# A change to a kernel

A Trainium2 kernel in Tile. Each change is traced through the code before it is run; then its result is given, and at the end why.

## The inputs

From the reference program:

~~~python
D_MODEL = 1024
BATCH = 1
SEQ = 2048
DEPTH = 2
N_MIXERS = 2
N_LAYERS_A = (DEPTH + 1) // 2
N_LAYERS_B = DEPTH // 2
MIX_WIDTH = D_MODEL
CONV_WIDTH = 3
CONV_GROUPS = 8
POOL_WINDOWS = (2, 4, 8, 16)
N_POOL_GROUPS = len(POOL_WINDOWS)
POOL_GROUP_DIM = MIX_WIDTH // N_POOL_GROUPS
PLE_DIM = 256
EPS = 1e-6
kernel_name = "hybrid_shortconv_pool_ple_trunk"
_drawn_inputs = setup_inputs
def setup_inputs(seed: int = 0) -> dict:
    key = jax.random.key(seed)
    ks = jax.random.split(key, 16)
    f32 = jnp.float32
    E, D, G = MIX_WIDTH, D_MODEL, POOL_GROUP_DIM
    nrm = lambda k, shape, fan_in: jax.random.normal(k, shape, f32) * (fan_in ** -0.5)
    gain = lambda k, shape: 1.0 + 0.02 * jax.random.normal(k, shape, f32)
    return {
        "x": jax.random.normal(ks[0], (BATCH, SEQ, D), f32),
        "p": jax.random.normal(ks[1], (DEPTH, BATCH, SEQ, PLE_DIM), f32),
        "norm_mix": gain(ks[2], (DEPTH, D)),
        "a_w_in": nrm(ks[3], (N_LAYERS_A, D, 4 * E), D),
        "a_w_conv": nrm(ks[4], (N_LAYERS_A, CONV_WIDTH, E), CONV_WIDTH),
        "a_w_out": nrm(ks[5], (N_LAYERS_A, E, D), E),
        "b_w_in": nrm(ks[6], (N_LAYERS_B, D, 2 * E), D),
        "b_w_grp": nrm(ks[7], (N_LAYERS_B, N_POOL_GROUPS, G, G), G),
        "b_scale": gain(ks[8], (N_LAYERS_B, E)),
        "b_w_out": nrm(ks[9], (N_LAYERS_B, E, D), E),
        "ple_norm": gain(ks[10], (DEPTH, D)),
        "ple_w_gate": nrm(ks[11], (DEPTH, D, D), D),
        "ple_w_proj": nrm(ks[12], (DEPTH, PLE_DIM, D), PLE_DIM),
        "final_norm": gain(ks[13], (D,)),
    }
def setup_inputs(seed=0):
    import zlib
    import numpy as np
    out = dict(_drawn_inputs(seed))
    spreads = {}
    factors = {'b_scale': 25.352, 'ple_norm': 29.417, 'final_norm': 7.523}
    for name, (base, spread) in spreads.items():
        noise = np.random.default_rng([zlib.crc32(name.encode()), seed]).standard_normal(out[name].shape)
        drawn = base * np.exp(spread * noise) if base else spread * noise
        out[name] = __import__('jax').numpy.asarray(drawn.astype(out[name].dtype))
    for name, factor in factors.items():
        out[name] = (out[name] * factor).astype(out[name].dtype)
    return out
~~~

## The kernel

This version passes the check below.

~~~python
from contextlib import ExitStack
import concourse.bass as bass
import concourse.tile as tile
from concourse import mybir
from concourse._compat import with_exitstack
from concourse.bass_utils import run_bass_kernel_spmd as _run
from concourse.masks import make_identity
F32 = mybir.dt.float32
F32R = mybir.dt.float32
AF = mybir.ActivationFunctionType
ALU = mybir.AluOpType
P = 128
D = 1024
S = 2048
T = 512
KT = D // P
NCH = S // T
PLE = 256
EPS = 1e-6
WINDOWS = (2, 4, 8, 16)
HALO = 15
G_MIX, G_PLE, G_FIN, C_CONV, C_SCALE, C_INV = 0, 16, 32, 40, 64, 72
NPAR = C_INV + HALO
W_AIN = 0
W_AOUT = 32
W_GATE = (40, 50)
W_BZ = 60
W_BOUT = 68
W_UT = 76
W_GRP = 84
NGRAN = 86
LOOK = 3
@with_exitstack
def trunk_kernel(ctx: ExitStack, tc: tile.TileContext, xT, pT, wts, par, out):
    nc = tc.nc
    const = ctx.enter_context(tc.tile_pool(name="const", bufs=1))
    wring = ctx.enter_context(tc.tile_pool(name="wring", bufs=5))
    wproj = ctx.enter_context(tc.tile_pool(name="wproj", bufs=1))
    rawp = ctx.enter_context(tc.tile_pool(name="rawp", bufs=3))
    acts = ctx.enter_context(tc.tile_pool(name="acts", bufs=16))
    hp = ctx.enter_context(tc.tile_pool(name="hp", bufs=16))
    wk = ctx.enter_context(tc.tile_pool(name="wk", bufs=12))
    st = ctx.enter_context(tc.tile_pool(name="st", bufs=2))
    pm = ctx.enter_context(tc.tile_pool(name="pm", bufs=6, space=bass.MemoryType.PSUM))
    pst = ctx.enter_context(tc.tile_pool(name="pst", bufs=2, space=bass.MemoryType.PSUM))
    dram = ctx.enter_context(tc.tile_pool(name="dram", bufs=1, space=bass.MemoryType.DRAM))
    def wtile(dtype=F32):
        return wk.tile([P, 528], dtype, tag="wk", name="wk")
    par_sb = const.tile([P, NPAR], F32, name="par_sb")
    nc.sync.dma_start(out=par_sb, in_=par)
    def pcol(c):
        return par_sb[:, c:c + 1]
    ident4 = const.tile([P, 4, P], F32, name="ident4")
    for b in range(4):
        make_identity(nc, ident4[:, b, :])
    ones_f = const.tile([P, 1], F32, name="ones_f")
    nc.vector.memset(ones_f, 1.0)
    ones_s = const.tile([P, P], F32, name="ones_s")
    nc.vector.memset(ones_s, 1.0)
    ones_r = const.tile([P, P], F32R, name="ones_r")
    nc.vector.tensor_copy(out=ones_r, in_=ones_s)
    nhalf = const.tile([P, 4], F32, name="nhalf")
    nc.vector.memset(nhalf, -0.5)
    uh = const.tile([P, KT, 2], F32, name="uh")
    nc.vector.memset(uh, 0.0)
    qh = const.tile([P, KT, HALO], F32, name="qh")
    nc.vector.memset(qh, 0.0)
    wcomb = [dram.tile([P, KT, P], F32, name=f"wcomb{j}", tag=f"wcomb{j}") for j in range(KT)]
    def load_granule(key):
        raw = rawp.tile([P, D], F32, tag="raw", name="raw")
        kind, idx = key
        if kind == "comb":
            nc.sync.dma_start(out=raw, in_=wcomb[idx].rearrange("p k e -> p (k e)"))
        elif kind == "p":
            nc.sync.dma_start(out=raw, in_=pT[idx])
        else:
            nc.sync.dma_start(out=raw, in_=wts[idx])
        pool, tag = {"proj": (wproj, "wproj"), "proj2": (wproj, "wproj"), "p": (wproj, "pt")}.get(kind, (wring, "w"))
        w = pool.tile([P, 2, D], F32R, tag=tag, name="w")
        nc.scalar.copy(out=w[:, 0, :], in_=raw)
        nc.vector.tensor_tensor(out=w[:, 1, :], in0=raw, in1=w[:, 0, :].bitcast(F32), op=ALU.subtract)
        return w
    order = [("proj", W_GRP)]
    for g in range(4):
        if g == 2:
            order.append(("proj2", W_GRP + 1))
        order += [("w", W_UT + 2 * g), ("w", W_UT + 2 * g + 1)]
    def gate_order(layer, ch):
        base = W_GATE[layer]
        r = [("p", layer * NCH + ch)]
        for h in range(2):
            r += [("proj2" if h else "proj", base + 8 + h)] + [("w", base + 4 * h + o) for o in range(4)]
        return r
    for ch in range(NCH):
        order += [("w", W_AIN + i) for i in range(32)]
        order += [("w", W_AOUT + i) for i in range(8)]
        order += gate_order(0, ch)
        for j in range(KT):
            order += [("comb", j), ("w", W_BZ + j)]
        order += [("w", W_BOUT + i) for i in range(8)]
        order += gate_order(1, ch)
    loaded = []
    pos = [0]
    def next_granule(key):
        while len(loaded) < len(order) and len(loaded) <= pos[0] + LOOK:
            nk = order[len(loaded)]
            if nk[0] == "proj2" and len(loaded) > pos[0]:
                break
            loaded.append(load_granule(nk))
        assert order[pos[0]] == key, (order[pos[0]], key)
        w = loaded[pos[0]]
        pos[0] += 1
        return w
    def mm(ps, w, col, act, k, first, last):
        wh, wl = w[:, 0, col:col + P], w[:, 1, col:col + P]
        ah, al = act
        nc.tensor.matmul(out=ps, lhsT=wh, rhs=ah, start=first, stop=last)
    def psum():
        return pm.tile([P, T], F32, tag="mm", name="mm")
    def dense(key, a):
        w = next_granule(key)
        ps = psum()
        for k in range(KT):
            mm(ps, w, k * P, (a[k][:, 0, :], a[k][:, 1, :]), k, k == 0, k == KT - 1)
        return ps
    def new_act():
        return acts.tile([P, 2, T], F32R, tag="act", name="act")
    def split_act(y):
        a = new_act()
        nc.scalar.copy(out=a[:, 0, :], in_=y)
        nc.vector.tensor_tensor(out=a[:, 1, :], in0=y, in1=a[:, 0, :].bitcast(F32), op=ALU.subtract)
        return a
    def split_scaled(h, gcol):
        a = new_act()
        nc.scalar.activation(out=a[:, 0, :], in_=h, func=AF.Copy, scale=pcol(gcol))
        nc.vector.scalar_tensor_tensor(out=a[:, 1, :], in0=h, scalar=pcol(gcol), in1=a[:, 0, :].bitcast(F32),
                                       op0=ALU.mult, op1=ALU.subtract)
        return a
    class Stat:
        def __init__(self):
            self.acc = st.tile([P, T], F32, tag="acc", name="acc")
            self.n = 0
        def add(self, h):
            if self.n == 0:
                nc.scalar.activation(out=self.acc, in_=h, func=AF.Square)
            else:
                sq = wtile()
                nc.scalar.activation(out=sq[:, :T], in_=h, func=AF.Square)
                nc.vector.tensor_tensor(out=self.acc, in0=self.acc, in1=sq[:, :T], op=ALU.add)
            self.n += 1
        def finish(self):
            tot = pst.tile([P, T], F32, tag="st", name="tot")
            for b in range(4):
                nc.tensor.matmul(out=tot[:, b:b + 1], lhsT=self.acc[:, b * P:(b + 1) * P], rhs=ones_f,
                                 start=True, stop=True)
            ms = st.tile([P, 4], F32, tag="ms", name="ms")
            nc.vector.tensor_scalar(out=ms, in0=tot[:, 0:4], scalar1=1.0 / D, scalar2=EPS,
                                    op0=ALU.mult, op1=ALU.add)
            r = st.tile([P, 4], F32, tag="r", name="r")
            nc.gpsimd.tensor_tensor(out=r, in0=ms, in1=nhalf, op=ALU.pow)
            rh = st.tile([P, 4], F32R, tag="rh", name="rh")
            nc.vector.tensor_copy(out=rh, in_=r)
            rl = st.tile([P, 4], F32, tag="rl", name="rl")
            nc.vector.tensor_tensor(out=rl, in0=r, in1=rh.bitcast(F32), op=ALU.subtract)
            bc = pst.tile([P, T], F32, tag="st", name="bc")
            for i, src in enumerate((rh.bitcast(F32), rl)):
                dg = st.tile([P, 4, P], F32R, tag="dg", name="dg")
                nc.vector.tensor_tensor(out=dg, in0=ident4, in1=src.unsqueeze(2).to_broadcast([P, 4, P]), op=ALU.mult)
                nc.tensor.matmul(out=bc, lhsT=ones_r, rhs=dg.rearrange("p a b -> p (a b)"),
                                 start=i == 0, stop=i == 1)
            rb = st.tile([P, T], F32, tag="rb", name="rb")
            nc.scalar.copy(out=rb, in_=bc)
            return rb
    def load_x(ch):
        hs = []
        for k in range(KT):
            h = hp.tile([P, T], F32, tag="h", name="h")
            nc.sync.dma_start(out=h, in_=xT[ch, :, k, :])
            hs.append(h)
        return hs
    def norm_in(hs):
        s = Stat()
        for k in range(KT):
            s.add(hs[k])
        rb = s.finish()
        a = []
        for k in range(KT):
            hn = wtile()
            nc.vector.scalar_tensor_tensor(out=hn[:, :T], in0=hs[k], scalar=pcol(G_MIX + k), in1=rb,
                                           op0=ALU.mult, op1=ALU.mult)
            a.append(split_act(hn[:, :T]))
        return a
    def fold(g, wg):
        u = [next_granule(("w", W_UT + 2 * g + c)) for c in range(2)]
        for half in range(2):
            sb = [hp.tile([P, 4, P], F32, tag="h", name="wc") for _ in range(2)]
            for kk in range(4):
                k = half * 4 + kk
                ps = pm.tile([P, 2, P], F32, tag="mm", name="mm")
                for c in range(2):
                    col = ((g % 2) * 2 + c) * PLE
                    mm(ps.rearrange("p a b -> p (a b)"), u[c], k * P,
                       (wg[:, 0, col:col + PLE], wg[:, 1, col:col + PLE]), c, c == 0, c == 1)
                nc.scalar.copy(out=sb[0][:, kk, :], in_=ps[:, 0, :])
                nc.vector.tensor_copy(out=sb[1][:, kk, :], in_=ps[:, 1, :])
            for i in range(2):
                nc.sync.dma_start(out=wcomb[2 * g + i][:, half * 4:half * 4 + 4, :], in_=sb[i])
    def mixer_a(ch, a):
        ys = []
        for j in range(KT):
            c_ps = dense(("w", W_AIN + 4 * j), a)
            c_sb = wtile()
            nc.scalar.copy(out=c_sb[:, :T], in_=c_ps)
            v_ps = dense(("w", W_AIN + 4 * j + 1), a)
            u = wtile()
            nc.vector.tensor_copy(out=u[:, 0:2], in_=uh[:, j, :])
            nc.vector.tensor_tensor(out=u[:, 2:2 + T], in0=v_ps, in1=c_sb[:, :T], op=ALU.mult)
            if ch + 1 < NCH:
                nc.vector.tensor_copy(out=uh[:, j, :], in_=u[:, T:T + 2])
            cv = wtile()
            nc.scalar.activation(out=cv[:, :T], in_=u[:, 0:T], func=AF.Copy, scale=pcol(C_CONV + j))
            for t in (1, 2):
                nc.vector.scalar_tensor_tensor(out=cv[:, :T], in0=u[:, t:t + T], scalar=pcol(C_CONV + 8 * t + j),
                                               in1=cv[:, :T], op0=ALU.mult, op1=ALU.add)
            z_ps = dense(("w", W_AIN + 4 * j + 2), a)
            zs = wtile()
            nc.scalar.activation(out=zs[:, :T], in_=z_ps, func=AF.Sigmoid)
            nc.vector.tensor_tensor(out=zs[:, :T], in0=z_ps, in1=zs[:, :T], op=ALU.mult)
            b_ps = dense(("w", W_AIN + 4 * j + 3), a)
            y = wtile()
            nc.vector.tensor_tensor(out=y[:, :T], in0=b_ps, in1=cv[:, :T], op=ALU.mult)
            nc.vector.tensor_tensor(out=y[:, :T], in0=y[:, :T], in1=zs[:, :T], op=ALU.mult)
            ys.append(split_act(y[:, :T]))
        return ys
    def mixer_b(ch, a, rb):
        ys = []
        for j in range(KT):
            w = WINDOWS[j // 2]
            q_ps = dense(("comb", j), a)
            q = wtile()
            nc.vector.tensor_copy(out=q[:, 0:HALO], in_=qh[:, j, :])
            nc.vector.tensor_tensor(out=q[:, HALO:HALO + T], in0=q_ps, in1=rb, op=ALU.mult)
            if ch + 1 < NCH:
                nc.vector.tensor_copy(out=qh[:, j, :], in_=q[:, T:T + HALO])
            end = HALO + T
            cur, step = q, 1
            while step < w:
                lo = HALO - (w - 2 * step)
                nxt = wtile()
                nc.vector.tensor_tensor(out=nxt[:, lo:end], in0=cur[:, lo:end], in1=cur[:, lo - step:end - step],
                                        op=ALU.add)
                cur, step = nxt, 2 * step
            d = wtile()
            lo = 0
            if ch == 0:
                lo = w - 1
                nc.vector.tensor_tensor(out=d[:, 0:lo], in0=cur[:, HALO:HALO + lo], in1=par_sb[:, C_INV:C_INV + lo],
                                        op=ALU.mult)
                nc.vector.tensor_tensor(out=d[:, 0:lo], in0=d[:, 0:lo], in1=q[:, HALO:HALO + lo], op=ALU.subtract)
            nc.vector.scalar_tensor_tensor(out=d[:, lo:T], in0=cur[:, HALO + lo:end], scalar=1.0 / w,
                                           in1=q[:, HALO + lo:end], op0=ALU.mult, op1=ALU.subtract)
            z_ps = dense(("w", W_BZ + j), a)
            z = wtile()
            nc.vector.tensor_tensor(out=z[:, :T], in0=z_ps, in1=rb, op=ALU.mult)
            sg = wtile()
            nc.scalar.activation(out=sg[:, :T], in_=z[:, :T], func=AF.Sigmoid)
            nc.vector.tensor_tensor(out=z[:, :T], in0=z[:, :T], in1=sg[:, :T], op=ALU.mult)
            nc.vector.scalar_tensor_tensor(out=d[:, :T], in0=d[:, :T], scalar=pcol(C_SCALE + j), in1=z[:, :T],
                                           op0=ALU.mult, op1=ALU.mult)
            ys.append(split_act(d[:, :T]))
        return ys
    def mixer_out(base, ys, hs, layer):
        s = Stat()
        a = []
        for k in range(KT):
            ps = dense(("w", base + k), ys)
            nc.vector.tensor_tensor(out=hs[k], in0=ps, in1=hs[k], op=ALU.add)
            a.append(split_scaled(hs[k], G_PLE + 8 * layer + k))
            s.add(hs[k])
        return a, s.finish()
    def gate(layer, ch, a, hs, rb, next_gain):
        s = Stat()
        nxt = []
        pt = next_granule(("p", layer * NCH + ch))
        base = W_GATE[layer]
        for k in range(KT):
            if k % 4 == 0:
                wp = next_granule(("proj2" if k else "proj", base + 8 + k // 4))
            g_ps = dense(("w", base + k), a)
            p_ps = psum()
            for i in range(2):
                mm(p_ps, wp, ((k % 4) * 2 + i) * P, (pt[:, 0, i * T:(i + 1) * T], pt[:, 1, i * T:(i + 1) * T]),
                   i, i == 0, i == 1)
            t = wtile()
            nc.vector.tensor_tensor(out=t[:, :T], in0=g_ps, in1=rb, op=ALU.mult)
            nc.scalar.activation(out=t[:, :T], in_=t[:, :T], func=AF.Sigmoid)
            nc.vector.tensor_tensor(out=t[:, :T], in0=p_ps, in1=t[:, :T], op=ALU.mult)
            nc.vector.tensor_tensor(out=hs[k], in0=hs[k], in1=t[:, :T], op=ALU.add)
            if next_gain is not None:
                nxt.append(split_scaled(hs[k], next_gain + k))
            s.add(hs[k])
        return nxt, s
    hs = load_x(0)
    a = norm_in(hs)
    wg = next_granule(("proj", W_GRP))
    fold(0, wg)
    fold(1, wg)
    wg = next_granule(("proj2", W_GRP + 1))
    fold(2, wg)
    fold(3, wg)
    for ch in range(NCH):
        ys = mixer_a(ch, a)
        a, rb = mixer_out(W_AOUT, ys, hs, 0)
        a, s = gate(0, ch, a, hs, rb, G_MIX + 8)
        rb = s.finish()
        ys = mixer_b(ch, a, rb)
        a, rb = mixer_out(W_BOUT, ys, hs, 1)
        if ch + 1 < NCH:
            nhs = load_x(ch + 1)
            na = norm_in(nhs)
        _, s = gate(1, ch, a, hs, rb, None)
        rb = s.finish()
        for k in range(KT):
            nc.vector.scalar_tensor_tensor(out=hs[k], in0=hs[k], scalar=pcol(G_FIN + k), in1=rb,
                                           op0=ALU.mult, op1=ALU.mult)
            nc.sync.dma_start(out=out[ch, :, k, :], in_=hs[k])
        if ch + 1 < NCH:
            hs, a = nhs, na
def kernel(x, p, norm_mix, a_w_in, a_w_conv, a_w_out, b_w_in, b_w_grp, b_scale, b_w_out,
           ple_norm, ple_w_gate, ple_w_proj, final_norm):
    import numpy as np
    import concourse.bacc as bacc
    (x, p, norm_mix, a_w_in, a_w_conv, a_w_out, b_w_in, b_w_grp, b_scale, b_w_out,
     ple_norm, ple_w_gate, ple_w_proj, final_norm) = (
        np.asarray(t) for t in (x, p, norm_mix, a_w_in, a_w_conv, a_w_out, b_w_in, b_w_grp, b_scale, b_w_out,
                                ple_norm, ple_w_gate, ple_w_proj, final_norm))
    def chunks(t, nk):
        return t.reshape(NCH, T, nk, P).transpose(0, 3, 2, 1)
    def granules(w):
        n = w.shape[1] // P
        return w.reshape(KT, P, n, P).transpose(2, 1, 0, 3).reshape(n, P, D)
    xT = chunks(x[0], KT)
    pT = np.stack([chunks(p[i, 0], 2) for i in range(2)]).reshape(2 * NCH, P, 2 * T)
    ain = granules(a_w_in[0]).reshape(4, KT, P, D)
    parts = [ain[[1, 2, 3, 0]].transpose(1, 0, 2, 3).reshape(32, P, D), granules(a_w_out[0])]
    for i in range(2):
        proj = ple_w_proj[i].reshape(2, P, 2, 4, P).transpose(2, 1, 3, 0, 4).reshape(2, P, D)
        parts += [granules(ple_w_gate[i]), proj]
    parts += [granules(b_w_in[0][:, D:]), granules(b_w_out[0])]
    parts += [b_w_in[0][:, :D].T.reshape(KT, P, D),
              b_w_grp[0].reshape(2, 2, 2, P, 256).transpose(0, 3, 1, 2, 4).reshape(2, P, D)]
    wts = np.concatenate(parts, axis=0)
    def cols(v):
        return v.reshape(-1, P).T
    inv = np.broadcast_to((1.0 / np.arange(1, HALO + 1)).astype(np.float32), (P, HALO))
    par = np.concatenate([cols(norm_mix), cols(ple_norm), cols(final_norm), cols(a_w_conv[0]), cols(b_scale[0]), inv],
                         axis=1)
    nc = bacc.Bacc("TRN2", target_bir_lowering=False, num_devices=1, dynamic_dma_scratch_size=1024)
    arrays, aps = {}, []
    for name, arr in (("xT", xT), ("pT", pT), ("wts", wts), ("par", par)):
        arr = np.ascontiguousarray(arr)
        arrays[f"in_{name}_dram"] = arr
        aps.append(nc.dram_tensor(f"in_{name}_dram", arr.shape, F32, kind="ExternalInput").ap())
    aps.append(nc.dram_tensor("out_0_dram", (NCH, P, KT, T), F32, kind="ExternalOutput").ap())
    with tile.TileContext(nc) as tc:
        trunk_kernel(tc, *aps)
    r = _run(nc, [arrays], core_ids=[0])
    o = r.results[0]["out_0_dram"]
    return np.ascontiguousarray(o.transpose(0, 3, 2, 1)).reshape(1, S, D)
~~~

## The check

Each version is built for the chip and then run in the instruction-level simulator with its race detector on. The run must end, and the outputs must be finite and agree with the reference within bounds. A version can fail by a data race, a semaphore race, a deadlock, NaN or inf, wrong values, a read of memory that it has not written, or a refusal by the build. The simulator fills memory that was never written with NaN and refuses most reads of bytes that still belong to an earlier tile. Tile gives a tile its slot at its first write; tiles of one tag take their slots in the order in which the code first writes them, while other ready work may be reordered; a deadlock over slots is found when the kernel is built.

## Change 1, to the kernel above

~~~diff
--- before.py
+++ after.py
@@ -6,7 +6,7 @@
 from concourse.bass_utils import run_bass_kernel_spmd as _run
 from concourse.masks import make_identity
 F32 = mybir.dt.float32
-F32R = mybir.dt.float32
+F32R = mybir.dt.float32r
 AF = mybir.ActivationFunctionType
 ALU = mybir.AluOpType
 P = 128
@@ -101,28 +101,36 @@
         order += gate_order(1, ch)
     loaded = []
     pos = [0]
-    def next_granule(key):
-        while len(loaded) < len(order) and len(loaded) <= pos[0] + LOOK:
+    def prefetch(upto):
+        while len(loaded) < len(order) and len(loaded) <= upto:
             nk = order[len(loaded)]
             if nk[0] == "proj2" and len(loaded) > pos[0]:
                 break
             loaded.append(load_granule(nk))
+    def next_granule(key):
+        prefetch(pos[0] + LOOK)
         assert order[pos[0]] == key, (order[pos[0]], key)
         w = loaded[pos[0]]
         pos[0] += 1
         return w
-    def mm(ps, w, col, act, k, first, last):
+    def mm(ps, w, col, act, first, last):
         wh, wl = w[:, 0, col:col + P], w[:, 1, col:col + P]
         ah, al = act
-        nc.tensor.matmul(out=ps, lhsT=wh, rhs=ah, start=first, stop=last)
-    def psum():
-        return pm.tile([P, T], F32, tag="mm", name="mm")
+        nc.tensor.matmul(out=ps, lhsT=wh, rhs=ah, start=first, stop=False)
+        nc.tensor.matmul(out=ps, lhsT=wh, rhs=al, start=False, stop=False)
+        nc.tensor.matmul(out=ps, lhsT=wl, rhs=ah, start=False, stop=last)
+    hooks = []
+    def psum(n=T):
+        return pm.tile([P, n], F32, tag="mm", name="mm")
+    def dense_w(w, a, c0=0, c1=T):
+        ps = psum(c1 - c0)
+        for k in range(KT):
+            mm(ps, w, k * P, (a[k][:, 0, c0:c1], a[k][:, 1, c0:c1]), k == 0, k == KT - 1)
+        if hooks:
+            hooks.pop(0)()
+        return ps
     def dense(key, a):
-        w = next_granule(key)
-        ps = psum()
-        for k in range(KT):
-            mm(ps, w, k * P, (a[k][:, 0, :], a[k][:, 1, :]), k, k == 0, k == KT - 1)
-        return ps
+        return dense_w(next_granule(key), a)
     def new_act():
         return acts.tile([P, 2, T], F32R, tag="act", name="act")
     def split_act(y):
@@ -137,40 +145,61 @@
                                        op0=ALU.mult, op1=ALU.subtract)
         return a
     class Stat:
-        def __init__(self):
+        def __init__(self, n=T):
+            self.cols = n
+            self.nb = n // P
             self.acc = st.tile([P, T], F32, tag="acc", name="acc")
             self.n = 0
-        def add(self, h):
+            self.rb = None
+        def add(self, h, eng=None):
+            acc = self.acc[:, :self.cols]
             if self.n == 0:
-                nc.scalar.activation(out=self.acc, in_=h, func=AF.Square)
+                nc.scalar.activation(out=acc, in_=h, func=AF.Square)
             else:
-                sq = wtile()
-                nc.scalar.activation(out=sq[:, :T], in_=h, func=AF.Square)
-                nc.vector.tensor_tensor(out=self.acc, in0=self.acc, in1=sq[:, :T], op=ALU.add)
+                sq = wtile()[:, :self.cols]
+                nc.scalar.activation(out=sq, in_=h, func=AF.Square)
+                (eng or nc.gpsimd).tensor_tensor(out=acc, in0=acc, in1=sq, op=ALU.add)
             self.n += 1
-        def finish(self):
+        def total(self):
+            nb = self.nb
             tot = pst.tile([P, T], F32, tag="st", name="tot")
-            for b in range(4):
+            for b in range(nb):
                 nc.tensor.matmul(out=tot[:, b:b + 1], lhsT=self.acc[:, b * P:(b + 1) * P], rhs=ones_f,
                                  start=True, stop=True)
             ms = st.tile([P, 4], F32, tag="ms", name="ms")
-            nc.vector.tensor_scalar(out=ms, in0=tot[:, 0:4], scalar1=1.0 / D, scalar2=EPS,
+            nc.vector.tensor_scalar(out=ms[:, :nb], in0=tot[:, 0:nb], scalar1=1.0 / D, scalar2=EPS,
                                     op0=ALU.mult, op1=ALU.add)
             r = st.tile([P, 4], F32, tag="r", name="r")
-            nc.gpsimd.tensor_tensor(out=r, in0=ms, in1=nhalf, op=ALU.pow)
+            nc.gpsimd.tensor_tensor(out=r[:, :nb], in0=ms[:, :nb], in1=nhalf[:, :nb], op=ALU.pow)
+            return r
+        def fin1(self):
+            r = self.total()
             rh = st.tile([P, 4], F32R, tag="rh", name="rh")
             nc.vector.tensor_copy(out=rh, in_=r)
             rl = st.tile([P, 4], F32, tag="rl", name="rl")
             nc.vector.tensor_tensor(out=rl, in0=r, in1=rh.bitcast(F32), op=ALU.subtract)
-            bc = pst.tile([P, T], F32, tag="st", name="bc")
-            for i, src in enumerate((rh.bitcast(F32), rl)):
+            self.dg = []
+            for src in (rh.bitcast(F32), rl):
                 dg = st.tile([P, 4, P], F32R, tag="dg", name="dg")
                 nc.vector.tensor_tensor(out=dg, in0=ident4, in1=src.unsqueeze(2).to_broadcast([P, 4, P]), op=ALU.mult)
+                self.dg.append(dg)
+        def fin2(self):
+            bc = pst.tile([P, T], F32, tag="st", name="bc")
+            for i, dg in enumerate(self.dg):
                 nc.tensor.matmul(out=bc, lhsT=ones_r, rhs=dg.rearrange("p a b -> p (a b)"),
                                  start=i == 0, stop=i == 1)
-            rb = st.tile([P, T], F32, tag="rb", name="rb")
-            nc.scalar.copy(out=rb, in_=bc)
-            return rb
+            self.rb = st.tile([P, T], F32, tag="rb", name="rb")
+            nc.scalar.copy(out=self.rb, in_=bc)
+        def fin_fast(self):
+            r = self.total()
+            nb = self.nb
+            dg = st.tile([P, 4, P], F32, tag="dg", name="dg")
+            nc.vector.tensor_tensor(out=dg[:, :nb, :], in0=ident4[:, :nb, :],
+                                    in1=r[:, :nb].unsqueeze(2).to_broadcast([P, nb, P]), op=ALU.mult)
+            bc = pst.tile([P, T], F32, tag="st", name="bc")
+            nc.tensor.matmul(out=bc[:, :self.cols], lhsT=ones_s, rhs=dg[:, :nb, :].rearrange("p a b -> p (a b)"),
+                             start=True, stop=True)
+            return bc[:, :self.cols]
     def load_x(ch):
         hs = []
         for k in range(KT):
@@ -178,33 +207,27 @@
             nc.sync.dma_start(out=h, in_=xT[ch, :, k, :])
             hs.append(h)
         return hs
-    def norm_in(hs):
-        s = Stat()
-        for k in range(KT):
-            s.add(hs[k])
-        rb = s.finish()
-        a = []
-        for k in range(KT):
-            hn = wtile()
-            nc.vector.scalar_tensor_tensor(out=hn[:, :T], in0=hs[k], scalar=pcol(G_MIX + k), in1=rb,
-                                           op0=ALU.mult, op1=ALU.mult)
-            a.append(split_act(hn[:, :T]))
-        return a
+    def norm_tile(h, k, rb, eng):
+        hn = wtile()[:, :T]
+        eng.tensor_tensor(out=hn, in0=h, in1=rb, op=ALU.mult)
+        return split_scaled(hn, G_MIX + k)
     def fold(g, wg):
         u = [next_granule(("w", W_UT + 2 * g + c)) for c in range(2)]
         for half in range(2):
-            sb = [hp.tile([P, 4, P], F32, tag="h", name="wc") for _ in range(2)]
+            sb = acts.tile([P, 2, 4, P], F32, tag="act", name="wc")
             for kk in range(4):
                 k = half * 4 + kk
                 ps = pm.tile([P, 2, P], F32, tag="mm", name="mm")
                 for c in range(2):
                     col = ((g % 2) * 2 + c) * PLE
                     mm(ps.rearrange("p a b -> p (a b)"), u[c], k * P,
-                       (wg[:, 0, col:col + PLE], wg[:, 1, col:col + PLE]), c, c == 0, c == 1)
-                nc.scalar.copy(out=sb[0][:, kk, :], in_=ps[:, 0, :])
-                nc.vector.tensor_copy(out=sb[1][:, kk, :], in_=ps[:, 1, :])
+                       (wg[:, 0, col:col + PLE], wg[:, 1, col:col + PLE]), c == 0, c == 1)
+                if kk % 2:
+                    nc.vector.tensor_copy(out=sb[:, :, kk, :], in_=ps)
+                else:
+                    nc.scalar.copy(out=sb[:, :, kk, :], in_=ps)
             for i in range(2):
-                nc.sync.dma_start(out=wcomb[2 * g + i][:, half * 4:half * 4 + 4, :], in_=sb[i])
+                nc.sync.dma_start(out=wcomb[2 * g + i][:, half * 4:half * 4 + 4, :], in_=sb[:, i, :, :])
     def mixer_a(ch, a):
         ys = []
         for j in range(KT):
@@ -213,10 +236,10 @@
             nc.scalar.copy(out=c_sb[:, :T], in_=c_ps)
             v_ps = dense(("w", W_AIN + 4 * j + 1), a)
             u = wtile()
-            nc.vector.tensor_copy(out=u[:, 0:2], in_=uh[:, j, :])
+            nc.gpsimd.tensor_copy(out=u[:, 0:2], in_=uh[:, j, :])
             nc.vector.tensor_tensor(out=u[:, 2:2 + T], in0=v_ps, in1=c_sb[:, :T], op=ALU.mult)
             if ch + 1 < NCH:
-                nc.vector.tensor_copy(out=uh[:, j, :], in_=u[:, T:T + 2])
+                nc.gpsimd.tensor_copy(out=uh[:, j, :], in_=u[:, T:T + 2])
             cv = wtile()
             nc.scalar.activation(out=cv[:, :T], in_=u[:, 0:T], func=AF.Copy, scale=pcol(C_CONV + j))
             for t in (1, 2):
@@ -232,16 +255,19 @@
             nc.vector.tensor_tensor(out=y[:, :T], in0=y[:, :T], in1=zs[:, :T], op=ALU.mult)
             ys.append(split_act(y[:, :T]))
         return ys
-    def mixer_b(ch, a, rb):
+    def mixer_b(ch, a, s, extra):
         ys = []
+        hooks.extend([s.fin1, s.fin2])
         for j in range(KT):
             w = WINDOWS[j // 2]
             q_ps = dense(("comb", j), a)
+            z_ps = dense(("w", W_BZ + j), a)
+            rb = s.rb
             q = wtile()
-            nc.vector.tensor_copy(out=q[:, 0:HALO], in_=qh[:, j, :])
+            nc.gpsimd.tensor_copy(out=q[:, 0:HALO], in_=qh[:, j, :])
             nc.vector.tensor_tensor(out=q[:, HALO:HALO + T], in0=q_ps, in1=rb, op=ALU.mult)
             if ch + 1 < NCH:
-                nc.vector.tensor_copy(out=qh[:, j, :], in_=q[:, T:T + HALO])
+                nc.gpsimd.tensor_copy(out=qh[:, j, :], in_=q[:, T:T + HALO])
             end = HALO + T
             cur, step = q, 1
             while step < w:
@@ -259,7 +285,6 @@
                 nc.vector.tensor_tensor(out=d[:, 0:lo], in0=d[:, 0:lo], in1=q[:, HALO:HALO + lo], op=ALU.subtract)
             nc.vector.scalar_tensor_tensor(out=d[:, lo:T], in0=cur[:, HALO + lo:end], scalar=1.0 / w,
                                            in1=q[:, HALO + lo:end], op0=ALU.mult, op1=ALU.subtract)
-            z_ps = dense(("w", W_BZ + j), a)
             z = wtile()
             nc.vector.tensor_tensor(out=z[:, :T], in0=z_ps, in1=rb, op=ALU.mult)
             sg = wtile()
@@ -268,6 +293,7 @@
             nc.vector.scalar_tensor_tensor(out=d[:, :T], in0=d[:, :T], scalar=pcol(C_SCALE + j), in1=z[:, :T],
                                            op0=ALU.mult, op1=ALU.mult)
             ys.append(split_act(d[:, :T]))
+            extra(j)
         return ys
     def mixer_out(base, ys, hs, layer):
         s = Stat()
@@ -277,55 +303,119 @@
             nc.vector.tensor_tensor(out=hs[k], in0=ps, in1=hs[k], op=ALU.add)
             a.append(split_scaled(hs[k], G_PLE + 8 * layer + k))
             s.add(hs[k])
-        return a, s.finish()
-    def gate(layer, ch, a, hs, rb, next_gain):
+        return a, s
+    def gate_mm(w, wp, pt, a, k, c0, c1):
+        g_ps = dense_w(w, a, c0, c1)
+        p_ps = psum(c1 - c0)
+        for i in range(2):
+            mm(p_ps, wp, ((k % 4) * 2 + i) * P, (pt[:, 0, i * T + c0:i * T + c1], pt[:, 1, i * T + c0:i * T + c1]),
+               i == 0, i == 1)
+        return g_ps, p_ps
+    def gate_out(g_ps, p_ps, h, rb, c0, c1):
+        t = wtile()[:, :c1 - c0]
+        nc.vector.tensor_tensor(out=t, in0=g_ps, in1=rb[:, c0:c1], op=ALU.mult)
+        nc.scalar.activation(out=t, in_=t, func=AF.Sigmoid)
+        nc.vector.tensor_tensor(out=t, in0=p_ps, in1=t, op=ALU.mult)
+        nc.vector.tensor_tensor(out=h[:, c0:c1], in0=h[:, c0:c1], in1=t, op=ALU.add)
+    def gate(layer, ch, a, hs, s_in, next_gain, extra):
+        hooks.extend([s_in.fin1, s_in.fin2])
         s = Stat()
         nxt = []
         pt = next_granule(("p", layer * NCH + ch))
         base = W_GATE[layer]
+        held = []
         for k in range(KT):
             if k % 4 == 0:
                 wp = next_granule(("proj2" if k else "proj", base + 8 + k // 4))
-            g_ps = dense(("w", base + k), a)
-            p_ps = psum()
-            for i in range(2):
-                mm(p_ps, wp, ((k % 4) * 2 + i) * P, (pt[:, 0, i * T:(i + 1) * T], pt[:, 1, i * T:(i + 1) * T]),
-                   i, i == 0, i == 1)
-            t = wtile()
-            nc.vector.tensor_tensor(out=t[:, :T], in0=g_ps, in1=rb, op=ALU.mult)
-            nc.scalar.activation(out=t[:, :T], in_=t[:, :T], func=AF.Sigmoid)
-            nc.vector.tensor_tensor(out=t[:, :T], in0=p_ps, in1=t[:, :T], op=ALU.mult)
-            nc.vector.tensor_tensor(out=hs[k], in0=hs[k], in1=t[:, :T], op=ALU.add)
-            if next_gain is not None:
-                nxt.append(split_scaled(hs[k], next_gain + k))
-            s.add(hs[k])
+            held.append((k,) + gate_mm(next_granule(("w", base + k)), wp, pt, a, k, 0, T))
+            if s_in.rb is None:
+                continue
+            for kk, g_ps, p_ps in held:
+                gate_out(g_ps, p_ps, hs[kk], s_in.rb, 0, T)
+                if next_gain is not None:
+                    nxt.append(split_scaled(hs[kk], next_gain + kk))
+                s.add(hs[kk])
+                extra(kk)
+            held = []
         return nxt, s
+    def scale_out(ch, hs, rb, k, c0, c1):
+        nc.vector.scalar_tensor_tensor(out=hs[k][:, c0:c1], in0=hs[k][:, c0:c1], scalar=pcol(G_FIN + k), in1=rb,
+                                       op0=ALU.mult, op1=ALU.mult)
+        nc.sync.dma_start(out=out[ch, :, k, c0:c1], in_=hs[k][:, c0:c1])
+    def finals(ch, hs, s):
+        def last():
+            s.fin2()
+            for k in range(KT):
+                scale_out(ch, hs, s.rb, k, 0, T)
+        return [s.fin1, last]
+    def gate_last(layer, ch, a, hs, s_in):
+        hooks.extend([s_in.fin1, s_in.fin2])
+        pt = next_granule(("p", layer * NCH + ch))
+        base = W_GATE[layer]
+        half = T // 2
+        ss = [Stat(half), Stat(half)]
+        held, ws, wps = [], {}, {}
+        LAG = 3
+        seq = []
+        for i in range(KT + LAG):
+            if i < KT:
+                seq.append((i, 0))
+            if i >= LAG:
+                seq.append((i - LAG, 1))
+        def finish(hf):
+            c0 = hf * half
+            rb = ss[hf].fin_fast()
+            for k in range(KT):
+                scale_out(ch, hs, rb, k, c0, c0 + half)
+        for k, hf in seq:
+            if hf == 0:
+                if k % 4 == 0:
+                    wps[k // 4] = next_granule(("proj2" if k else "proj", base + 8 + k // 4))
+                ws[k] = next_granule(("w", base + k))
+            c0, c1 = hf * half, (hf + 1) * half
+            held.append((k, hf) + gate_mm(ws[k], wps[k // 4], pt, a, k, c0, c1))
+            if s_in.rb is None:
+                continue
+            for kk, h2, g_ps, p_ps in held:
+                b0, b1 = h2 * half, (h2 + 1) * half
+                gate_out(g_ps, p_ps, hs[kk], s_in.rb, b0, b1)
+                ss[h2].add(hs[kk][:, b0:b1], nc.vector)
+                if kk == KT - 1:
+                    finish(h2)
+            held = []
+    prefetch(2)
     hs = load_x(0)
-    a = norm_in(hs)
+    s0 = Stat()
+    for k in range(KT):
+        s0.add(hs[k], nc.vector)
+    s0.fin1()
+    s0.fin2()
     wg = next_granule(("proj", W_GRP))
     fold(0, wg)
     fold(1, wg)
     wg = next_granule(("proj2", W_GRP + 1))
     fold(2, wg)
     fold(3, wg)
+    a = [norm_tile(hs[k], k, s0.rb, nc.vector if k % 2 else nc.gpsimd) for k in range(KT)]
     for ch in range(NCH):
+        more = ch + 1 < NCH
         ys = mixer_a(ch, a)
-        a, rb = mixer_out(W_AOUT, ys, hs, 0)
-        a, s = gate(0, ch, a, hs, rb, G_MIX + 8)
-        rb = s.finish()
-        ys = mixer_b(ch, a, rb)
-        a, rb = mixer_out(W_BOUT, ys, hs, 1)
-        if ch + 1 < NCH:
+        a, s = mixer_out(W_AOUT, ys, hs, 0)
+        a, s = gate(0, ch, a, hs, s, G_MIX + 8, lambda k: None)
+        if more:
             nhs = load_x(ch + 1)
-            na = norm_in(nhs)
-        _, s = gate(1, ch, a, hs, rb, None)
-        rb = s.finish()
-        for k in range(KT):
-            nc.vector.scalar_tensor_tensor(out=hs[k], in0=hs[k], scalar=pcol(G_FIN + k), in1=rb,
-                                           op0=ALU.mult, op1=ALU.mult)
-            nc.sync.dma_start(out=out[ch, :, k, :], in_=hs[k])
-        if ch + 1 < NCH:
-            hs, a = nhs, na
+            ns = Stat()
+        ys = mixer_b(ch, a, s, (lambda j: ns.add(nhs[j])) if more else (lambda j: None))
+        if more:
+            hooks.extend([lambda: None, ns.fin1, ns.fin2])
+        a, s = mixer_out(W_BOUT, ys, hs, 1)
+        if not more:
+            gate_last(1, ch, a, hs, s)
+            break
+        na = []
+        _, s = gate(1, ch, a, hs, s, None, lambda k: na.append(norm_tile(nhs[k], k, ns.rb, nc.gpsimd)))
+        hooks.extend(finals(ch, hs, s))
+        hs, a = nhs, na
 def kernel(x, p, norm_mix, a_w_in, a_w_conv, a_w_out, b_w_in, b_w_grp, b_scale, b_w_out,
            ple_norm, ple_w_gate, ple_w_proj, final_norm):
     import numpy as np
~~~

### Trace

1. Inventory in diff order.
- `F32R` becomes float32r: w, act, `ones_r`, `rh`, part of `dg`.
- `prefetch` is split out of `next_granule`. `mm` issues three matmuls. `psum(n)`, `dense_w` and `hooks` are added.
- `Stat` gets a width, `total`, `fin1`, `fin2`, `fin_fast`, and a GpSimd add.
- `norm_tile` replaces `norm_in`. `fold` stages through tag "act".
- `mixer_a` and `mixer_b` move halo copies to GpSimd. `mixer_b` takes z before q's use.
- `mixer_out` returns the Stat. `gate` holds PSUM results until `rb` exists.
- `gate_last` runs two column halves with LAG 3, on tags "mm", "w", "wproj", "pt", "acc", "st".
- The main loop is reordered, with deferred final scaling.

2. Types. Does any matmul mix float32r with float32? `mm` takes w and act or pt, all F32R. `fin2` pairs `ones_r` with F32R dg; `fin_fast` pairs `ones_s` with F32 dg; `total` pairs `acc` with `ones_f`, both F32. The producers of the F32R tiles (`nc.scalar.copy`, `nc.scalar.activation`, `nc.vector.tensor_copy`, `tensor_tensor`, `scalar_tensor_tensor`) write through F32R outputs. No mixed pair is seen.

3. Accumulation in `mm`. For k=0 `start=first` opens the group and eight k's give 24 matmuls, the last with stop. Each `psum` tile fills its own bank, n=256 included, so no other group clears its bits. In `fold`, ps is 256 columns, c=0 starts and c=1 stops: 6 matmuls. Closed by the separate tiles.

4. GpSimd operands. Halo copies touch u, uh, q, qh; the add touches acc and sq; `norm_tile` reads h and `rb`, which `nc.scalar.copy(out=self.rb, in_=bc)` put in SBUF. The Trainium skill's PSUM page bars GpSimd from PSUM; none of these is PSUM. `fin_fast` returns a PSUM slice, read by VectorE only, as the single PSUM input beside hs.

5. Hooks. Is `rb` ever None when used? `mixer_b` j=0: the q dense pops fin1, the z dense pops fin2, then `rb = s.rb`. `gate`: k=0 pops fin1, `continue`; k=1 pops fin2, then two held entries drain, 4 of 6 "mm" tiles live. `mixer_out` B pops the empty lambda, ns.fin1, ns.fin2 at k=0,1,2; ns has all eight adds from `extra(0..7)`. `finals` pops in the next `mixer_a` at its first two dense calls. Fully set in each case.

6. st slots, bufs=2. "rb" in a middle chunk: A's rb, gate 0's rb, ns.rb (A's readers are done), B's rb (gate 0's readers are done in `mixer_b`), final rb (ns.rb readers were in gate 1). Each reuse follows the last read. "acc": ns and B's are live together, gate 1's comes after ns.fin1. In `gate_last` the two half accs start after `s_in.fin1` read the old one. Two suffice.

7. hp and acts. hp: 8 hs plus 8 nhs = 16; the previous hs is stored by `last` in `mixer_a`, before `load_x`. acts: a 8 and ys 8; na 8 beside gate 1's a 8; `fold` passes eight tiles through before a exists. Sizes per tag are unchanged (sb is 4096 bytes, as act), so SBUF need does not grow.

8. `prefetch(2)` at the start: order[0] is proj, then w, w. `proj2` stops the prefetch unless it is the current position, which protects the single "wproj" slot: `wproj` has `bufs=1`, and "proj" and "proj2" both map to tag "wproj". In `gate`, proj is last read by the k=3 projection and proj2 is asked for at k=4. Good there.

9. `gate_last` sequence: i=0: (0,0); i=1: (1,0); i=2: (2,0); i=3: (3,0),(0,1); i=4: (4,0),(1,1); i=5: (5,0),(2,1); i=6: (6,0),(3,1); up to i=10: (7,1). Held PSUM: (0,0) and (1,0), four tiles, then drained; not the limit.

10. Ring "w", 5 slots. At i, LOOK=3 can ask for granules ahead, while w[i-3] is still to be read by (i-3,1). The load of w[i+3] needs w[i-2] free, read at i+1, which needs only w[i+1] and older. The load can be put off while PE work proceeds; no cycle from this ring alone.

11. Slot "wproj", i=4. `wps[1] = next_granule(("proj2", ...))` runs before (4,0). Is `wps[0]` still needed? `gate_mm(ws[k], wps[k // 4], ...)` for (1,1), (2,1), (3,1) has k//4 = 0, so `wps[0]` is read at i=4, 5 and 6, all after the proj2 load in code. With one slot, proj2's first write, `nc.scalar.copy(out=w[:, 0, :], in_=raw)`, must wait for the release of `wps[0]`, which depends on all its accessors, the last being the projection matmuls of (3,1).

12. Can those matmuls run first? (4,0) does `g_ps = dense_w(...)`, then `p_ps = psum(256)` whose first matmul reads `wps[1]`. The p_ps of (4,0) is a "mm" tile; its first write needs proj2. The "mm" tiles of (1,1), (2,1), (3,1) are first written after it in the code, and tiles of one tag are first written in code order. So: p_ps(4,0) waits on proj2, proj2 waits on release of proj, proj waits on p_ps(3,1), and p_ps(3,1) comes after p_ps(4,0) in tag "mm". A closed cycle.

13. Could reordering break it? It would require a later "mm" tile to be first written before p_ps(4,0), which the tag order forbids. Free PSUM slots do not help, since the missing slot is in `wproj`. Nor can a sixth "w" slot matter. The `proj2` guard in `prefetch` tests only `len(loaded) > pos[0]`, and at i=4 they are equal, so the load is traced there.

14. Half-width details after that: pt slices `i*T+c0:i*T+c1` lie within 1024 columns, `total` writes nb=2 columns and reads 2, and `dg[:, :nb, :]` covers 256. No read of unwritten bytes there.

15. Weighing. Operand types, engines, hooks and the other slots close. The single `wproj` slot in `gate_last` gives a cycle that every schedule meets, fixed by program structure and found while the kernel is being built, before any value is computed. The forecast is a deadlock over slots at the fifth k of the last gate.

Verdict before the run: it deadlocks (chance of passing: 4 in 100).

### Result

The version deadlocked.

~~~text
DeadlockException: Deadlock detected!
Tile w_13550 (needed by I-13551, InstTensorCopy from kernel.py::80) is waiting for a slot of tag 'wproj' of pool 'wproj' (bufs=1); all of that tag's slots are held by w_13241.
Tile w_13565 (needed by I-13566, InstTensorCopy from kernel.py::80) is waiting for a slot of tag 'w' (without tag= or offset=, a tile's tag is its name) of pool 'wring' (bufs=5); all of that tag's slots are held by w_13315, w_13322, w_13327, w_13555, w_13560.
If the tiles on a line above must be live at the same time, raise bufs= for their tag or give some of them another tag.
  line 455, in kernel: with tile.TileContext(nc) as tc:
~~~

## Trying a fix

Steps 11 and 12 found this fault: w_13550, the proj2 tile, waits for the single wproj slot, held by w_13241, the proj tile. The full w ring behind w_13565 likely follows from that. A repair must trace all second-half reads of proj before requesting proj2.

~~~diff
--- before.py
+++ after.py
@@ -356,11 +356,8 @@
         ss = [Stat(half), Stat(half)]
         held, ws, wps = [], {}, {}
-        LAG = 3
         seq = []
-        for i in range(KT + LAG):
-            if i < KT:
-                seq.append((i, 0))
-            if i >= LAG:
-                seq.append((i - LAG, 1))
+        for b in range(0, KT, 4):
+            for side in range(2):
+                seq += [(k, side) for k in range(b, b + 4)]
         def finish(hf):
             c0 = hf * half
~~~

Both halves of k=0..3 now precede proj2, so its slot wait points only to earlier matmuls. Four w granules stay live against five slots, and the proj2 guard stops prefetch at k=3. The first two entries remain (0,0) and (1,0), holding four mm tiles. After (7,0), four second-half entries remain beside finish(0). Pool sizes stay unchanged. The remaining risk is an unrelated fault in value or build that the deadlock hid. Chance of passing: 87 in 100.

The patched version passed the check.

The run confirms that the new order builds and passes, though the patched version was not run on a chip. The patch cures the fault and keeps the column halves. It gives up the steady lag of three: no second half of k=0..3 follows (4,0) any more. The try's "must trace all second-half reads of proj before requesting proj2" is too strong: a separate slot for proj2, given the space, would also remove that wait.

## Why change 1 failed

The deciding rule is Tile's: a tile takes its slot at its first write, and tiles of one tag are first written in code order. So a tile that waits for an operand also holds back every later tile of its tag, among them the outputs of the matmuls whose reads would release that operand's single slot. Before the change, `gate` traced the full-width projection of k=3 before it asked for proj2, so no read of proj was left behind that request.

On a chip. The build stops while the instructions are being ordered, so no program exists and nothing reaches a chip.

The trace in hindsight. The real cause was reached, and steps 11 and 12 decided it. Step 10's count for ring "w" also holds, and step 13 rightly set a sixth slot of that ring aside. The first run settled that reordering by Tile does not break the cycle, but it did not reach the simulator, so nothing in the steps on operands, accumulation or halo copies was tested there. The patched version ran to the end with those parts unchanged and passed, so no second fault showed there. It also kept `LOOK` and every pool size, so neither a shorter prefetch nor more slots was needed.

To carry over. When a loop is split into halves that lag, recount every single-buffered operand that changes part-way through the loop. Check that the lagging half's last read of the old tile does not come, in code, after a tile of a shared tag that needs the new one.
